# A change to a kernel

A Trainium2 kernel in raw Bass. Each change is traced through the code before it is run; then its result is given, and at the end why.

## The inputs

From the reference program:

~~~python
D_MODEL = 2048
BATCH = 1
SEQ = 256
DEPTH = 1
CHUNK = 64
QUERY_BLOCK = 128
SB_HEADS = 8
SB_HEAD_DIM = 128
MLA_HEADS = 8
MLA_NOPE_DIM = 128
MLA_ROPE_DIM = 64
MLA_V_DIM = 128
MLA_Q_RANK = 768
MLA_KV_RANK = 512
N_BRANCHES = 2
D_FF = -(-8 * D_MODEL // (3 * 256)) * 256
ROPE_THETA = 10000.0
NORM_EPS = 1e-6
NEG_INF = -1e30
SB_WIDTH = SB_HEADS * SB_HEAD_DIM
MLA_QK_DIM = MLA_NOPE_DIM + MLA_ROPE_DIM
IN_WIDTHS = [SB_WIDTH, SB_WIDTH, SB_WIDTH, MLA_Q_RANK, MLA_KV_RANK, MLA_ROPE_DIM, N_BRANCHES * D_MODEL]
D_IN = int(sum(IN_WIDTHS))
IN_OFFSETS = [int(o) for o in np.cumsum(IN_WIDTHS)[:-1]]
DEPTH_2 = 2
GRID_W = 64
N_MIXERS = 2
BLOCK_Q = 128
CHUNK_2 = 128
RMS_EPS = 1e-6
LN_EPS = 1e-5
A_HEADS = 16
A_KV_HEADS = 4
A_HEAD_DIM = D_MODEL // A_HEADS
A_GROUP = A_HEADS // A_KV_HEADS
A_WIDTH = A_HEADS * A_HEAD_DIM
A_KV_WIDTH = A_KV_HEADS * A_HEAD_DIM
A_IN = 2 * A_WIDTH + 2 * A_KV_WIDTH
R_HEADS = 8
R_QK_DIM = D_MODEL // R_HEADS
R_V_DIM = 2 * R_QK_DIM
def setup_inputs(seed=0):
    out = dict(first_inputs(seed))
    for name, value in second_inputs(seed + 1).items():
        if name != "x":
            out[name + "_2"] = value
    return out
def setup_inputs(seed=0):
    import zlib
    import numpy as np
    out = dict(_drawn_inputs(seed))
    spreads = {}
    factors = {'q_norm': 2.935, 'attn_q_gain_2': 8.0, 'attn_k_gain_2': 8.0}
    for name, (base, spread) in spreads.items():
        noise = np.random.default_rng([zlib.crc32(name.encode()), seed]).standard_normal(out[name].shape)
        drawn = base * np.exp(spread * noise) if base else spread * noise
        out[name] = __import__('jax').numpy.asarray(drawn.astype(out[name].dtype))
    for name, factor in factors.items():
        out[name] = (out[name] * factor).astype(out[name].dtype)
    return out
~~~

## The kernel

This version passes the check below. Parts that the changes do not touch are left out, as marked.

~~~python
from contextlib import ExitStack
import numpy as np
import concourse.bass as bass
from concourse import mybir
F32, F32R, I32 = mybir.dt.float32, mybir.dt.float32r, mybir.dt.int32
ALU = mybir.AluOpType
ACT = mybir.ActivationFunctionType
AX = mybir.AxisListType
ds = bass.ds
P = 128
T = 2
TOK = T * P
D = 2048
DK = D // P
# ... lines 15 to 26 left out
R = 4
UE = 1024
CW = 512
UNITS = {}
# ... lines 31 to 34 left out
    UNITS[_name] = _n
# ... lines 36 to 40 left out
def at_least(eng, sem, value):
    if not (isinstance(value, int) and value <= 0):
        eng.wait_ge(sem, value)
def repeat(eng, n, body, own=None, last=False):
# ... lines 45 to 49 left out
    end = n - 1 if last else n
# ... lines 51 to 63 left out
        self.eng, self.sem = eng, sem
# ... lines 65 to 86 left out
def slot_of(base, i, per):
    return base % R, base // R + i * (per // R), base + i * per
def build(nc, x, xT, positions, g_pre, w_in, b_gate, g_lat, w_uq, w_ukv, w_o_sb, w_o_mla, w_out, g_post_mix,
# ... lines 90 to 93 left out
    with ExitStack() as ctx:
# ... lines 95 to 97 left out
        def place(name, shape, dt, offset):
            n = 4
            for s in shape[1:]:
                n *= s
            assert offset + n <= lo_end + size, (name, offset + n - lo_end, size)
            return nc.alloc_sbuf_tensor_at(name, shape, dt, offset=offset)
# ... lines 104 to 110 left out
        raw = put("raw", [P, R, UE], F32)
        whi = put("whi", [P, R, UE], F32R)
        wlo = put("wlo", [P, R, UE], F32R)
# ... lines 114 to 124 left out
        gffn_c = put("gffn_c", [P, DK], F32)
# ... lines 126 to 146 left out
        h0 = -(-top[0] // 512) * 512
        h = place("h", [P, T, D], F32, h0)
        K = 1024
# ... lines 150 to 164 left out
        W = h0 + 86 * K
# ... lines 166 to 175 left out
        bias_t = place("bias_t", [P, CW], F32, W + 22 * K)
# ... lines 177 to 186 left out
        gt = place("gt", [P, 2, T, CW], F32, h0 + 16 * K)
        mixT = place("mixT", [P, DK, TOK], F32, h0 + 24 * K)
        osh1 = place("osh1", [P, 4, TOK], F32R, h0 + 40 * K)
        osl1 = place("osl1", [P, 4, TOK], F32R, h0 + 44 * K)
        gbc1 = place("gbc1", [P, D], F32, W)
        tmp1 = place("tmp1", [P, D], F32, W + 8 * K)
# ... lines 193 to 195 left out
        gbc2 = place("gbc2", [P, D], F32, h0 + 68 * K)
        tmp2 = place("tmp2", [P, D], F32, h0 + 76 * K)
        aqT = place("aqT", [P, A_H + A_KV, TOK], F32, h0 + 16 * K)
        av = place("av", [P, T, CW], F32, h0 + 36 * K)
        agT = place("agT", [P, DK, TOK], F32, h0 + 40 * K)
# ... lines 201 to 210 left out
        obuf = place("obuf", [P, T, CW], F32, h0 + 84 * K)
        sqt = place("sqt", [P, T, CW], F32, h0 + 88 * K)
# ... lines 213 to 224 left out
        onorm = place("onorm", [P, 2, T, R_V], F32, h0 + 68 * K)
        rgT = place("rgT", [P, 32, TOK], F32, h0 + 76 * K)
        rt = place("rt", [P, CW], F32, h0 + 108 * K)
# ... lines 228 to 233 stand in the diff
        whole = [acc[:].rearrange("p a b c -> p (a b c)"), aux[:].rearrange("p a c -> p (a c)")]
        names = {}
        def sem(name):
            if name not in names:
                names[name] = ctx.enter_context(nc.semaphore(name))
            return names[name]
        landed = [sem(f"weights_landed{s}") for s in range(R)]
        hi_done, lo_done, used = sem("hi_done"), sem("lo_done"), sem("unit_used")
        consts, act_own, dve_own = sem("consts"), sem("act_own"), sem("dve_own")
        block = ctx.enter_context(nc.Block())
        @block.sync
        def _(sp):
            def load(base, i, per, src, width):
                slot, turn, n = slot_of(base, i, per)
                at_least(sp, lo_done, n - R + 1)
                if width == UE:
                    dst = raw[:, slot]
                else:
                    dst = raw[:, slot, 0:2 * width].rearrange("p (k n) -> p k n", k=2)
                sp.dma_start(dst, src).then_inc(landed[slot], 16)
            def chunk(base, i, per, w, units, col, width=CW, row0=0):
# ... lines 255 to 257 left out
            def rows(name, n_kt, w):
                def body(i):
                    for k in range(2):
                        for half in range(2):
                            load(UNITS[name] + 2 * k + half, i, 4,
                                 w[ds(i * 2 * P + k * P, P), half * UE:(half + 1) * UE], UE)
                repeat(sp, n_kt // 2, body)
            repeat(sp, 4, lambda i: chunk(UNITS["qk"], i, 8, w_in, 8, i * CW))
            for c in range(3):
                chunk(UNITS["lat"] + 8 * c, 0, 8, w_in, 8, 3072 + c * 448, 448)
            for c in range(2):
                chunk(UNITS["v"] + 8 * c, 0, 8, w_in, 8, 2048 + c * CW)
            for c in range(4):
                chunk(UNITS["uq"] + 3 * c, 0, 4, w_uq, 3, c * 384, 384)
            for c in range(4):
                chunk(UNITS["ukv"] + 2 * c, 0, 4, w_ukv, 2, c * CW)
            def gate(i):
                chunk(UNITS["gate"], i, 8, w_in, 8, i * CW + 4416)
            repeat(sp, 8, gate)
            def mix(i):
                chunk(UNITS["mix"], i, 8, w_o_sb, 4, i * CW)
                chunk(UNITS["mix"] + 4, i, 8, w_o_mla, 4, i * CW)
            repeat(sp, 4, mix)
            rows("out", DK, w_out)
            def up(i):
                chunk(UNITS["up"], i, 16, w_gate_up, 8, i * CW)
                chunk(UNITS["up"] + 8, i, 16, w_gate_up, 8, i * CW + D_FF)
            repeat(sp, 11, up)
            rows("down", 44, w_down)
            repeat(sp, 3, lambda i: [chunk(UNITS["aqkv"] + 8 * c, i, 16, a_w_in, 8, i * 1024 + c * CW) for c in range(2)])
            repeat(sp, 4, lambda i: chunk(UNITS["ag"], i, 8, a_w_in, 8, i * CW + 3072))
            rows("aout", DK, a_w_out)
            def ret(i):
                cols = [i * CW, i * CW + 2048, i * 1024 + 4096, i * 1024 + 4608, i * 1024 + 8192, i * 1024 + 8704]
                for c, col in enumerate(cols):
                    chunk(UNITS["ret"] + 8 * c, i, 48, r_w_in, 8, col)
            repeat(sp, 4, ret)
            rows("rout", 32, r_w_out)
            for n in range(4 * T):
                t, cols = n // 4, slice(n % 4 * CW, (n % 4 + 1) * CW)
# ... lines 298 to 301 left out
        def _(pool):
# ... lines 303 to 306 left out
            bring("consts", [(ident[:], c_ident), (gffn_c[:], g_ffn), (glat_c[:], g_lat),
                             (pos_i[:], positions), (invf[:], c_invf.partition_broadcast(P))])
            bring("masks", [(mask_raw[:, 0:P], c_ntri), (mask_raw[:, P:2 * P], c_nones),
                            (mask_raw[:, 2 * P:5 * P], c_mask_sb), (mask_raw[:, 5 * P:9 * P], c_mask_mla)])
# ... lines 311 to 331 stand in the diff
                              (dist[:, 0], c_dist_f.rearrange("(t p) n -> p t n", p=P)),
                              (dist[:, 1], c_dist_b.rearrange("(t p) n -> p t n", p=P)),
                              (lg[:], r_decay.partition_broadcast(P))])
            pool.wait_ge(sem("dve_stage"), DVE_STAGE["ret_end"])
            bring("gains_in", [(lng2[:, 0], ln_gain[1].partition_broadcast(P)), (lng2[:, 1], ln_bias[1].partition_broadcast(P))])
            pool.wait_ge(sem("gains_in"), 96)
            for b in range(4):
                cols = slice(b * CW, (b + 1) * CW)
# ... lines 340 to 344 left out
        def _(pe):
# ... lines 346 to 349 left out
            def unit(base, i, per, pair, kt0, restart=None, sh=xh, sl=xl, width=CW):
                slot, turn, n = slot_of(base, i, per)
                pe.wait_ge(lo_done, n + 1)
                for k in range(2):
                    for t in range(T):
                        tok = slice(t * P, (t + 1) * P)
                        last = three(acc[:, pair, t, 0:width], sh[:, kt0 + k, tok], sl[:, kt0 + k, tok],
                                     whi[:, slot, k * width:(k + 1) * width], wlo[:, slot, k * width:(k + 1) * width],
                                     start=k == 0 and kt0 in (0, restart), stop=False)
                last.then_inc(used, 1)
# ... lines 360 to 365 left out
            def rows(name, n_kt, sh, sl, free, turned):
                def by_tile(i):
                    for t in range(T):
                        tok = slice(t * P, (t + 1) * P)
                        for half in range(2):
                            if i == 0 and t == 0:
                                free(half)
                            for c in range(2):
                                cols = slice(c * CW, (c + 1) * CW)
                                for k in range(2):
                                    slot, turn, n = slot_of(UNITS[name] + 4 * i + 2 * k + half, 0, 4)
                                    if t == 0 and c == 0:
                                        pe.wait_ge(sem(name + "_stage"), i * 2 + k + 1)
                                        pe.wait_ge(lo_done, n + 1)
                                    buf = (2 * i + k) % 4
                                    last = three(banks[4 * t + 2 * half + c], sh[:, buf, tok], sl[:, buf, tok],
                                                 whi[:, slot, cols], wlo[:, slot, cols], start=i == 0 and k == 0, stop=False)
                                    if t == 1 and c == 1 and k == 0:
                                        last.then_inc(used, half + 1)
                                if (t, half, c) == (1, 1, 1):
                                    last.then_inc(used, 1)
                                elif i:
                                    last.then_inc(sem("bank_done"), 1)
                        if i == 0 and t == 0:
                            turned()
                def body(i):
                    for k in range(4):
                        pe.wait_ge(sem(name + "_stage"), i * 4 + k + 3)
                        for half in range(2):
                            slot, turn, n = slot_of(UNITS[name] + 4 + 2 * k + half, i, 8)
                            pe.wait_ge(lo_done, n + 1)
# ... lines 397 to 403 left out
                            last.then_inc(used, 1)
# ... lines 405 to 493 left out
            for c in range(4):
# ... lines 495 to 500 left out
                for u in range(2):
                    slot, turn, n = slot_of(UNITS["ukv"] + 2 * c + u, 0, 4)
                    pe.wait_ge(lo_done, n + 1)
# ... lines 504 to 509 left out
                    last.then_inc(used, 1)
# ... lines 511 to 629 left out
            rows("out", DK, osh1, osl1, lambda half: pe.wait_ge(sem(f"mix_free{half}"), 4), mix_turned)
            def turn_tile(t, done, name):
                for b in range(4):
                    pe.wait_ge(sem(done), 4 * t + b + 1)
# ... lines 634 to 637 left out
            def first_units(name, phase, done):
                turn_tile(0, done, name)
                for t in range(T):
                    if t == 1:
                        turn_tile(1, done, name)
# ... lines 643 to 655 stand in the diff
            def up_turn(j):
                pe.wait_ge(sem("up_dve"), j + 1)
                at_least(pe, sem("up_cpA"), j)
                at_least(pe, sem("up_cpD"), j)
                turn_blocks(s0, 4).then_inc(sem("up_tr"), 1)
            first_units("ffn", "up", "mixer_done")
            def up(i):
                first = isinstance(i, int) and i == 0
                at_least(pe, sem("up_act"), i)
                for u in range(4 if first else 0, 16):
# ... lines 666 to 669 left out
                    unit(UNITS["up"] + u, i, 16, u // 8, 2 * (u % 8))
                    if u == 3 and not (isinstance(i, int) and i == 0):
                        up_turn(i - 1)
            repeat(pe, 11, up)
# ... lines 674 to 677 left out
            rows("down", 44, osh2, osl2, lambda half: pe.wait_ge(sem("up_dve" if half else "up_act"), 11), up_turned)
            first_units("a", "aqkv", "ffn_done")
# ... lines 680 to 684 left out
            def a_q(i):
                for c in range(2):
# ... lines 687 to 689 left out
                    for u in range(4 if first else 0, 8):
                        if first and u in (4, 6):
                            pe.wait_ge(sem("a_xlo"), u // 2 + 5)
                        unit(UNITS["aqkv"] + 8 * c + u, i, 16, c, 2 * u)
# ... lines 694 to 696 left out
            for c in range(4, 6):
                pe.wait_ge(sem("a_evA"), c - 1)
                pe.wait_ge(sem("a_evD"), c - 1)
                for u in range(8):
                    unit(UNITS["aqkv"] + 8 * c + u, 0, 8, c % 2, 2 * u)
# ... lines 702 to 801 left out
            def ret(i):
                first = isinstance(i, int) and i == 0
                for c in range(6):
                    at_least(pe, sem("r_evA"), i * 6 + c - 1)
                    at_least(pe, sem("r_evD"), i * 6 + c - 1)
                    for u in range(4 if first and c == 0 else 0, 8):
                        if first and c == 0 and u in (4, 6):
                            pe.wait_ge(sem("r_xlo"), u // 2 + 5)
                        unit(UNITS["ret"] + 8 * c + u, i, 48, c % 2, 2 * u)
# ... lines 811 to 828 left out
            repeat(pe, 4, ret)
# ... lines 830 to 840 left out
        def _(act):
            own = Own(act, act_own)
            A = nc.scalar.activation
            def split(base, i, per):
                slot, turn, n = slot_of(base + R, i, per)
# ... lines 846 to 853 stand in the diff
                    act.wait_ge(used, i * 8 + UNITS[name] + 2 * kt0 - 6)
                else:
                    act.wait_ge(used, UNITS[name] - 8)
                A(sh[:, kt0 % 4], src[:, kt] if isinstance(kt, int) else src[:, ds(kt, 1)].squeeze(1),
                      ACT.Copy).then_inc(sem(name + "_sthi"), 1)
            def rows(name, n_kt, src, sh, turned):
                base = UNITS[name]
                turned()
                for u in range(4):
                    split(base + u, 0, 4)
                for kt in (4, 5):
                    stage(name, src, sh, kt)
                def body(i, more=True):
                    for k in range(4):
                        for half in range(2):
                            split(base + 4 + 2 * k + half, i, 8)
                        if more or k < 2:
                            stage(name, src, sh, 6 + k, i)
                repeat(act, (n_kt - 4) // 4 - 1, body)
                body((n_kt - 4) // 4 - 1, more=False)
            pieces = [0, 2, 4, 8, 12, DK]
# ... lines 875 to 887 left out
            for u in range(R):
                split(u - R, 0, R)
# ... lines 890 to 899 left out
            def ev(name, c, pair, base, dst, scale, src=None):
                act.wait_ge(used, base)
# ... lines 902 to 976 left out
            for c in range(4):
# ... lines 978 to 983 left out
                act.wait_ge(used, UNITS["ukv"] + 2 * (c + 1))
# ... lines 985 to 1015 left out
            def gate_bias(i):
                act.dma_start(bias_t[:], b_gate[ds(i * CW, CW)].partition_broadcast(P)).then_inc(sem("bias_in"), 16)
# ... lines 1018 to 1090 left out
            def mix(i):
                first = isinstance(i, int) and i == 0
                for u in range(8):
                    split(UNITS["mix"] + u, i, 8)
# ... lines 1095 to 1097 left out
                    if u == 0:
                        act.wait_ge(sem("gate_out"), 16 * (7 if first else 8))
                        at_least(act, sem("mix_dve"), i)
                        for b in range(2):
                            src = gates_dram[:, ds(i * CW + b * D, CW)].rearrange("(t p) n -> p t n", p=P)
# ... lines 1103 to 1113 left out
            rows("out", DK, mixT, osh1, mix_turned)
            def bank_ready(name, end, b):
                if b < 7:
                    act.wait_ge(sem("bank_done"), BANKED[name] + b + 1)
                else:
                    act.wait_ge(used, end)
            def squares(name, end, b):
                bank_ready(name, end, b)
                if b >= 4:
                    act.wait_ge(sem("ss_banks"), BANKED[name] // 7 * 8 + b - 3)
                A((s0, s1)[b % 4 // 2][:, b % 2], banks[b], ACT.Square,
                  accum_out=ssum[:, b:b + 1]).then_inc(sem("ss_banks"), 1)
            def hi_of_tile(name, t, b, gain=None):
                act.wait_ge(sem(name + "_tr"), 4 * t + b + 1)
                src, dst = banks[4 * t + b], xh[:, 4 * b:4 * b + 4, t * P:(t + 1) * P]
                if gain is None:
                    last = A(dst, src.rearrange("p (k n) -> p k n", k=4), ACT.Copy)
                else:
# ... lines 1132 to 1152 stand in the diff
                    act.wait_ge(sem("ss_ffn") if t else sem("ss_banks"), 2 if t else 8)
                    for half in range(2):
                        A((s0, s1)[half][:].rearrange("p a b -> p (a b)"), h[:, t, half * 1024:(half + 1) * 1024], ACT.Square,
# ... lines 1156 to 1159 left out
            def up(i):
                for u in range(16):
                    split(UNITS["up"] + u, i, 16)
                    if u == 14 and isinstance(i, int) and i == 10:
                        for kt in range(4):
                            stage("down", actT, osh2, kt)
# ... lines 1166 to 1169 left out
                    if u == 7:
                        if isinstance(i, int) and i == 0:
                            act.wait_ge(sem("dve_stage"), DVE_STAGE["r2"])
                        act.wait_ge(used, i * 16 + UNITS["up"] + 8)
# ... lines 1174 to 1176 left out
            repeat(act, 11, up, last=True)
            def up_turned():
                up_cp(10)
# ... lines 1180 to 1186 stand in the diff
                A(s0[:, 0], acc[:, pair, 0], ACT.Copy).then_inc(sem("a_evA"), 1)
            def a_sq(c):
                act.wait_ge(sem("a_evA"), c + 1)
# ... lines 1190 to 1194 left out
            def a_q(i):
                for c in range(2):
                    for u in range(8):
                        split(UNITS["aqkv"] + 8 * c + u, i, 16)
                    if not (isinstance(i, int) and i == 0 and c == 0):
                        a_cp(i * 2 + c - 1)
                    a_ev(i * 2 + c, c, i * 16 + 8 * (c + 1) + UNITS["aqkv"])
                    a_sq(i * 2 + c)
            repeat(act, 2, a_q)
            for c in range(4, 6):
                for u in range(8):
                    split(UNITS["aqkv"] + 8 * c + u, 0, 8)
                a_cp(c - 1)
                if c == 4:
                    a_ev(c, 0, UNITS["aqkv"] + 40)
                    a_sq(c)
                else:
                    act.wait_ge(used, UNITS["aqkv"] + 48)
# ... lines 1213 to 1230 left out
            def ag_silu(g, pair):
                act.wait_ge(used, g * 8 + UNITS["ag"] + 8)
                at_least(act, sem("ag_gated"), g)
                A(s0[:], acc[:, pair], ACT.Silu).then_inc(sem("ag_silu"), 1)
            def ag(i):
                for c in range(2):
# ... lines 1237 to 1252 left out
                    for u in range(8):
                        split(UNITS["ag"] + 8 * c + u, i, 16)
                        if c == 1 and u == 6 and isinstance(i, int) and i == 1:
                            for kt in range(4):
                                stage("aout", agT, osh3, kt)
# ... lines 1258 to 1268 left out
            ag_silu(3, 1)
            def ag_turned():
                ag_cp(3, aux[:, 0])
# ... lines 1272 to 1278 stand in the diff
                A(lg[:], lg[:], ACT.Ln, scale=-1.0, bias=1.0).then_inc(sem("act_stage"), 1)
            def r_ev(i, c):
                act.wait_ge(used, i * 48 + 8 * (c + 1) + UNITS["ret"])
# ... lines 1282 to 1307 left out
            def ret(i):
                first = isinstance(i, int) and i == 0
                for c in range(6):
                    for u in range(8):
                        split(UNITS["ret"] + 8 * c + u, i, 48)
# ... lines 1313 to 1332 left out
            repeat(act, 4, ret, last=True)
# ... lines 1334 to 1339 left out
            for b in range(4):
                cols = slice(b * CW, (b + 1) * CW)
                A(h[:, 0, cols], h[:, 0, cols], ACT.Identity, scale=rs_y[:, 0:1], bias=shift[:, 0:1]).then_inc(sem("scaled"), 1)
        @block.vector
        def _(dve):
            own = Own(dve, dve_own)
            V = nc.vector
            def f32(x_):
                return x_.bitcast(F32)
            def flat(x_):
                return x_.rearrange("p a b -> p (a b)")
            def at(t_, n):
                return t_[:, n] if isinstance(n, int) else t_[:, ds(n, 1)].squeeze(1)
            def split(base, i, per):
                slot, turn, n = slot_of(base + R, i, per)
# ... lines 1355 to 1362 stand in the diff
                if kt0 >= 4:
                    dve.wait_ge(used, i * 8 + UNITS[name] + 2 * kt0 - 6)
                else:
                    dve.wait_ge(used, UNITS[name] - 8)
                V.tensor_tensor(sl[:, kt0 % 4], at(src, kt), f32(sh[:, kt0 % 4]), ALU.subtract).then_inc(sem(name + "_stage"), 1)
            def rows(name, n_kt, src, sh, sl, turned):
                base = UNITS[name]
                turned()
                for u in range(4):
                    split(base + u, 0, 4)
                for kt in (4, 5):
                    stage(name, src, sh, sl, kt)
                def body(i, more=True):
                    for k in range(4):
                        for half in range(2):
                            split(base + 4 + 2 * k + half, i, 8)
                        if more or k < 2:
                            stage(name, src, sh, sl, 6 + k, i)
                repeat(dve, (n_kt - 4) // 4 - 1, body)
                body((n_kt - 4) // 4 - 1, more=False)
# ... lines 1383 to 1405 left out
            def x_lo(k):
                dve.wait_ge(sem("x_hi"), k + 1)
                V.scalar_tensor_tensor(xl[:, k], xT_raw[:, k], gpre_c[:, k:k + 1], f32(xh[:, k]),
                                       ALU.mult, ALU.subtract).then_inc(sem("x_split"), 1)
            for u in range(R):
                split(u - R, 0, R)
# ... lines 1412 to 1419 left out
            def ev(name, dst, src, scale, done):
                dve.wait_ge(used, done)
# ... lines 1422 to 1494 left out
            def lat_lo(blocks):
                for b in blocks:
                    dve.wait_ge(sem("lat_hi"), b // 2 * 2 + 2)
                    V.scalar_tensor_tensor(latTl[:, b], aux[:, b // 2 % 4, (b % 2) * TOK:(b % 2 + 1) * TOK],
                                           glat_c[:, b:b + 1], f32(latTh[:, b]), ALU.mult, ALU.subtract).then_inc(sem("lat_lo"), 1)
            for c in range(2):
                for u in range(8):
# ... lines 1502 to 1506 left out
                    if c == 0 and u == 7:
                        lat_lo(range(8, 10))
                        dve.wait_ge(sem("act_stage"), ACT_STAGE["kr_hi"])
                        V.tensor_tensor(krl[:], aux[:, 1, 0:TOK], f32(krh[:]), ALU.subtract).then_inc(sem("kr_lo"), 1)
# ... lines 1511 to 1528 left out
            for c in range(4):
# ... lines 1530 to 1533 left out
                dve.wait_ge(used, UNITS["ukv"] + 2 * (c + 1))
# ... lines 1535 to 1554 left out
            def sb_rest(n, hi):
                dve.wait_ge(sem(hi), n + 1)
                if hi == "sb_hi":
                    dve.wait_ge(sem("sb_L"), n + 1)
                V.tensor_tensor(sbl[:], sbt[:], f32(sbh[:]), ALU.subtract).then_inc(sem("sb_split"), 1)
            def sb_out(n):
                dve.wait_ge(sem("sb_yh"), n + 1)
                V.tensor_tensor(two(yTl, n * 2), aux[:, 2:4, 0:TOK], f32(two(yTh, n * 2)), ALU.subtract).then_inc(sem("sb_y"), 1)
            def gate_ev(i, pair, done):
                dve.wait_ge(sem("bias_in"), 16 * (i + 1) if isinstance(i, int) else i * 16 + 16)
                at_least(dve, sem("gate_out"), i * 16)
                dve.wait_ge(used, done)
# ... lines 1567 to 1593 left out
            def mla_stage(n, hh, i):
# ... lines 1595 to 1599 left out
                V.tensor_tensor(mql[:, hh, 3].rearrange("p (t d) -> p t d", t=T),
                                vm[:, :, ds(n, 1)].squeeze(2) if not isinstance(n, int) else vm[:, :, n],
                                f32(mqh[:, hh, 3]).rearrange("p (t d) -> p t d", t=T), ALU.subtract).then_inc(sem("mla_stage"), 1)
# ... lines 1603 to 1611 left out
            def mla_pl(n):
                dve.wait_ge(sem("mla_ph"), n + 1)
                V.tensor_tensor(flat(mpl[:]), aux[:, 1], f32(flat(mph[:])), ALU.subtract).then_inc(sem("mla_pl"), 1)
            def mla_out(n):
                dve.wait_ge(sem("mla_yh"), n + 1)
                V.tensor_tensor(at(yTl, n + 8), aux[:, 2, 0:TOK], f32(at(yTh, n + 8)), ALU.subtract).then_inc(sem("mla_y"), 1)
# ... lines 1618 to 1641 left out
            def mix(i):
                for u in range(8):
                    split(UNITS["mix"] + u, i, 8)
# ... lines 1645 to 1656 left out
                dve.wait_ge(used, i * 8 + UNITS["mix"] + 8)
# ... lines 1658 to 1667 left out
            rows("out", DK, mixT, osh1, osl1, mix_turned)
            def bank_ready(name, end, b):
                if b < 7:
                    dve.wait_ge(sem("bank_done"), BANKED[name] + b + 1)
                else:
                    dve.wait_ge(used, end)
            def lo_of_tile(name, t, b, gain=None):
                dve.wait_ge(sem(name + "_xhi"), 4 * t + b + 1)
                src, tok = banks[4 * t + b], slice(t * P, (t + 1) * P)
                if gain is None:
                    last = V.tensor_tensor(xl[:, 4 * b:4 * b + 4, tok], src.rearrange("p (k n) -> p k n", k=4),
                                           f32(xh[:, 4 * b:4 * b + 4, tok]), ALU.subtract)
                else:
                    for k in range(4):
                        kt = 4 * b + k
# ... lines 1683 to 1694 stand in the diff
                        if t == 1 and b:
# ... lines 1696 to 1701 stand in the diff
                    for b in range(4):
                        V.scalar_tensor_tensor(cols(h[:, t], b), cols(tmp, b), rs_y[:, t:t + 1], cols(h[:, t], b),
                                               ALU.mult, ALU.add).then_inc(sem(done), 1)
                for b in range(4):
# ... lines 1706 to 1712 stand in the diff
                own.step(V.tensor_scalar(rs_v[:, 0:2], ssum[:, 0:2], 1.0 / D, EPS, ALU.mult, ALU.add))
                rsqrt(2)
                own.step(V.tensor_copy(r2[:], rs_y[:, 0:2]))
# ... lines 1716 to 1719 left out
            def up(i):
                for u in range(16):
                    split(UNITS["up"] + u, i, 16)
                    if u == 14 and isinstance(i, int) and i == 10:
                        for kt in range(4):
                            stage("down", actT, osh2, osl2, kt)
# ... lines 1726 to 1729 left out
                dve.wait_ge(used, i * 16 + UNITS["up"] + 16)
# ... lines 1731 to 1734 left out
            repeat(dve, 11, up, last=True)
            def up_turned():
                up_cp(10)
                dve.wait_ge(sem("up_cpA"), 11)
# ... lines 1739 to 1745 stand in the diff
                own.mark(V.tensor_tensor(cgs[:, 2 * w], ctab[:, 0], gain.broadcast_to([P, T, HD]), ALU.mult))
                for q in range(4):
                    other = q ^ 1
                    own.mark(V.tensor_tensor(cgs[:, 2 * w + 1, :, 32 * q:32 * q + 32], ctab[:, 1, :, 32 * q:32 * q + 32],
                                             gain[:, :, 32 * other:32 * other + 32].broadcast_to([P, T, 32]), ALU.mult))
            own.wait()
            def a_ev(c, pair, done):
                dve.wait_ge(used, done)
                V.tensor_copy(s0[:, 1], acc[:, pair, 1]).then_inc(sem("a_evD"), 1)
            def heads_rotate(dst, tmp, src, cos, sin, heads, quarter):
                n = 4 * quarter
                dv, sv = (x_.rearrange("p (h d) -> p h d", h=heads) for x_ in (dst, src))
                tv = tmp.rearrange("p (h d) -> p h d", h=heads)
# ... lines 1759 to 1765 left out
                return V.tensor_tensor(dst, dst, tmp, ALU.add)
# ... lines 1767 to 1784 left out
            def a_part(base, i, per, c, skip_cp, w):
                for u in range(8):
                    split(base + u, i, per)
# ... lines 1788 to 1793 left out
            def a_q(i):
                for c in range(2):
                    n = i * 2 + c
                    if c == 0 and isinstance(i, int) and i == 0:
                        for u in range(8):
                            split(UNITS["aqkv"] + u, 0, 16)
                    else:
                        a_part(UNITS["aqkv"] + 8 * c, i, 16, n, False, 0)
# ... lines 1802 to 1807 left out
            dve.wait_ge(used, UNITS["aqkv"] + 48)
            V.tensor_copy(av[:, 1], acc[:, 1, 1]).then_inc(sem("a_evD"), 1)
            def ag_q(n, e):
                dve.wait_ge(sem("ag_qh"), n + 1)
                V.tensor_tensor(aql[:, e % 2], at(aqT, n), f32(aqh[:, e % 2]), ALU.subtract).then_inc(sem("ag_q"), 1)
# ... lines 1813 to 1818 left out
            def ag_pl(n):
                dve.wait_ge(sem("ag_ph"), n + 1)
                V.tensor_tensor(flat(apl[:]), aux[:, 2], f32(flat(aph[:])), ALU.subtract).then_inc(sem("ag_pl"), 1)
# ... lines 1822 to 1836 left out
            def ag(i):
                for c in range(2):
# ... lines 1839 to 1843 left out
                    V.tensor_tensor(kvl[:, c, 0], at(aqT, g + 16), f32(kvh[:, c, 0]), ALU.subtract)
                    V.tensor_tensor(kvl[:, c, 1].rearrange("p (t d) -> p t d", t=T), av[:, :, ds(g * HD, HD)],
                                    f32(kvh[:, c, 1]).rearrange("p (t d) -> p t d", t=T),
                                    ALU.subtract).then_inc(sem("ag_kv"), 1)
                    for u in range(8):
                        split(UNITS["ag"] + 8 * c + u, i, 16)
                        if c == 1 and u == 6 and isinstance(i, int) and i == 1:
                            for kt in range(4):
                                stage("aout", agT, osh3, osl3, kt)
# ... lines 1853 to 1875 left out
            rows("aout", DK, agT, osh3, osl3, ag_turned)
            def add_layer_norm(product, end, tab, done, name=None):
                def cols(x_, b):
                    return x_[:, b * CW:(b + 1) * CW]
                def added(t, b):
                    bank_ready(product, end, 4 * t + b)
                    own.mark(V.scalar_tensor_tensor(cols(h[:, t], b), cols(h[:, t], b), float(ALPHA), banks[4 * t + b],
                                                    ALU.mult, ALU.add))
# ... lines 1884 to 1889 stand in the diff
                        dve.wait_ge(dve_own, ready)
                        own.mark(V.bn_stats(stats[:, t, b], cols(h[:, t], b)))
                    if t == 1 and name:
                        lo_of_tile(name, 0, 3)
# ... lines 1894 to 1901 left out
                    rsqrt_one(t, lambda b: own.mark(V.scalar_tensor_tensor(
                        cols(h[:, t], b), cols(h[:, t], b), mv[:, t, 0:1], cols(tab[:, 0], b), ALU.subtract, ALU.mult)))
                    for b in range(4):
                        V.scalar_tensor_tensor(cols(h[:, t], b), cols(h[:, t], b), rs_y[:, t:t + 1], cols(tab[:, 1], b),
                                               ALU.mult, ALU.add).then_inc(sem(done), 1)
# ... lines 1907 to 1910 left out
            add_layer_norm("aout", UNITS["ret"], lng1, "attn_done", "r")
            def r_ev(i, c):
                dve.wait_ge(used, i * 48 + 8 * (c + 1) + UNITS["ret"])
# ... lines 1914 to 1918 left out
                elif c < 4:
                    dve.wait_ge(sem("r_evA"), i * 6 + c + 1)
                    V.tensor_tensor(rvl[:, c - 2], acc[:, c % 2], f32(rvh[:, c - 2]), ALU.subtract).then_inc(sem("r_evD"), 1)
# ... lines 1922 to 1939 left out
            def r_qlo(n, which):
                for b in range(2):
                    dve.wait_ge(sem("r_qhi"), n * 2 + b + 1)
                    V.tensor_tensor(flat(rql[:, which, 2 * b:2 * b + 2]), aux[:, b],
                                    f32(flat(rqh[:, which, 2 * b:2 * b + 2])), ALU.subtract).then_inc(sem("r_qlo"), 1)
# ... lines 1945 to 1948 left out
            def r_plo(n, hh):
                dve.wait_ge(sem("r_ph"), n + 1)
                V.tensor_tensor(ptl[:, hh], dmat[:, hh], f32(pth[:, hh]), ALU.subtract).then_inc(sem("r_pl"), 1)
# ... lines 1952 to 1969 left out
            def ret(i):
# ... lines 1971 to 2074 left out
~~~

## The check

Each version is built for the chip and then run in the instruction-level simulator with its race detector on. The run must end, and the outputs must be finite and agree with the reference within bounds. A version can fail by a data race, a semaphore race, a deadlock, NaN or inf, wrong values, a read of memory that it has not written, or a refusal by the build. The simulator fills memory that was never written with NaN and refuses most reads of bytes that still belong to an earlier tile.

## Change 1, to the kernel above

~~~diff
--- before.py
+++ after.py
@@ -228,6 +228,24 @@
         osh4 = place("osh4", [P, 4, TOK], F32R, h0 + 16 * K)
         osl4 = place("osl4", [P, 4, TOK], F32R, h0 + 20 * K)
         lng2 = place("lng2", [P, 2, D], F32, h0 + 32 * K)
+        apart = {}
+        def set_apart(first, places):
+            for j, at_kb in enumerate(places):
+                apart[first + j] = place(f"apart{first + j}", [P, 2, UE], F32R, h0 + at_kb * K)
+        set_apart(UNITS["up"], (102, 16, 24, 32))
+        set_apart(UNITS["aqkv"], (24, 32, 40, 48))
+        set_apart(UNITS["ret"], (88, 96, 40, 48))
+        def halves(slot, n):
+            if isinstance(n, int) and n in apart:
+                return apart[n][:, 0], apart[n][:, 1]
+            return whi[:, slot], wlo[:, slot]
+        def used_first(n):
+            if isinstance(n, int):
+                if n in apart:
+                    return 0
+                if n - R in apart:
+                    return n - 2 * R + 1
+            return n - R + 1
         acc = ctx.enter_context(nc.psum_tensor("acc", [P, 2, T, CW], F32))
         aux = ctx.enter_context(nc.psum_tensor("aux", [P, 4, CW], F32))
         banks = [acc[:, 0, 0], acc[:, 0, 1], acc[:, 1, 0], acc[:, 1, 1], aux[:, 0], aux[:, 1], aux[:, 2], aux[:, 3]]
@@ -311,21 +329,14 @@
             pool.wait_ge(sem("dve_stage"), DVE_STAGE["mla_end"])
             pool.dma_start(h[:], x.rearrange("(t p) n -> p t n", p=P)).then_inc(sem("x_again"), 16)
             bring("gains_in", [(gbc1[:], g_post_mix.partition_broadcast(P))])
-            def lo_between(phase):
-                for u in range(4):
-                    slot, turn, n = slot_of(UNITS[phase] + u, 0, R)
-                    pool.wait_ge(hi_done, n + 1)
-                    nc.gpsimd.tensor_tensor(wlo[:, slot], raw[:, slot], whi[:, slot].bitcast(F32),
-                                            ALU.subtract).then_inc(lo_done, 1)
-            lo_between("up")
+            pool.wait_ge(used, UNITS["up"])
             bring("gains_in", [(gbc2[:], g_post_ffn.partition_broadcast(P))])
-            lo_between("aqkv")
+            pool.wait_ge(used, UNITS["aqkv"])
             bring("tables_in", [(gtab[:, 0], a_q_gain.partition_broadcast(P)), (gtab[:, 1], a_k_gain.partition_broadcast(P)),
                               (ctab[:, 0], c_cos_a.rearrange("(t p) n -> p t n", p=P)),
                               (ctab[:, 1], c_sin_a.rearrange("(t p) n -> p t n", p=P))])
             pool.wait_ge(sem("dve_stage"), DVE_STAGE["attn_end"])
             bring("gains_in", [(lng1[:, 0], ln_gain[0].partition_broadcast(P)), (lng1[:, 1], ln_bias[0].partition_broadcast(P))])
-            lo_between("ret")
             pool.wait_ge(sem("attn_done"), 5)
             bring("tables_in", [(rcs[:, 0], c_cos_r.rearrange("(t p) n -> p t n", p=P)),
                               (rcs[:, 1], c_sin_r.rearrange("(t p) n -> p t n", p=P)),
@@ -643,13 +654,14 @@
                     tok = slice(t * P, (t + 1) * P)
                     for u in range(4):
                         slot, turn, n = slot_of(UNITS[phase] + u, 0, 4)
+                        hi, lo = halves(slot, n)
                         if t == 0:
                             pe.wait_ge(lo_done, n + 1)
                         if u % 2 == 0:
                             pe.wait_ge(sem(name + "_xlo"), 4 * t + u // 2 + 1)
                         for k in range(2):
                             last = three(acc[:, 0, t], xh[:, 2 * u + k, tok], xl[:, 2 * u + k, tok],
-                                         whi[:, slot, k * CW:(k + 1) * CW], wlo[:, slot, k * CW:(k + 1) * CW],
+                                         hi[:, k * CW:(k + 1) * CW], lo[:, k * CW:(k + 1) * CW],
                                          start=u == 0 and k == 0, stop=False)
                         if t == 1:
                             last.then_inc(used, 1)
@@ -846,8 +858,8 @@
                 if isinstance(n, int) and n >= N_UNITS:
                     return
                 act.wait_ge(landed[slot], 16 * (turn + 1))
-                at_least(act, used, n - R + 1)
-                A(whi[:, slot], raw[:, slot], ACT.Copy).then_inc(hi_done, 1)
+                at_least(act, used, used_first(n))
+                A(halves(slot, n)[0], raw[:, slot], ACT.Copy).then_inc(hi_done, 1)
             def stage(name, src, sh, kt0, i=0):
                 kt = i * 4 + kt0
                 if kt0 >= 4:
@@ -1132,21 +1144,19 @@
                     for k in range(4):
                         last = A(dst[:, k], src[:, k * P:(k + 1) * P], ACT.Copy, scale=gain[:, 4 * b + k:4 * b + k + 1])
                 last.then_inc(sem(name + "_xhi"), 1)
-            def between(product, name, phase, gain=None, normed=True):
-                for b in range(8 if normed else 0):
-                    squares(product, UNITS[phase], b)
-                    if b == 5:
-                        split(UNITS[phase] - R, 0, R)
-                if not normed:
-                    split(UNITS[phase] - R, 0, R)
-                split(UNITS[phase] - R + 1, 0, R)
+            def between(product, n_kt, name, phase, gain=None, normed=True):
+                act.wait_ge(sem(product + "_stage"), n_kt)
                 for b in range(4):
-                    hi_of_tile(name, 0, b, gain)
-                    if b < 2:
-                        split(UNITS[phase] - R + b + 2, 0, R)
-                for b in range(4):
-                    hi_of_tile(name, 1, b, gain)
-            between("out", "ffn", "up", gffn_c)
+                    split(UNITS[phase] - R + b, 0, R)
+                    if normed:
+                        squares(product, UNITS[phase], b)
+                if normed:
+                    for b in range(4, 8):
+                        squares(product, UNITS[phase], b)
+                for t in range(T):
+                    for b in range(4):
+                        hi_of_tile(name, t, b, gain)
+            between("out", DK, "ffn", "up", gffn_c)
             def h_squares():
                 for t in range(T):
                     act.wait_ge(sem("mixer_done"), 4 * t + 4)
@@ -1180,7 +1190,7 @@
                 act.wait_ge(sem("up_cpA"), 11)
                 act.wait_ge(sem("up_cpD"), 11)
             rows("down", 44, actT, osh2, up_turned)
-            between("down", "a", "aqkv")
+            between("down", 44, "a", "aqkv")
             def a_ev(c, pair, done):
                 act.wait_ge(used, done)
                 at_least(act, sem("a_rot"), c)
@@ -1272,7 +1282,7 @@
                 act.wait_ge(sem("ag_cpA"), 4)
                 act.wait_ge(sem("ag_cpD"), 4)
             rows("aout", DK, agT, osh3, ag_turned)
-            between("aout", "r", "ret", normed=False)
+            between("aout", DK, "r", "ret", normed=False)
             def log_decays():
                 act.wait_ge(sem("tables_in"), 144)
                 own.step(A(lg[:], lg[:], ACT.Exp, scale=-float(np.log(2.0))))
@@ -1355,8 +1365,9 @@
                 if isinstance(n, int) and n >= N_UNITS:
                     return
                 dve.wait_ge(hi_done, n + 1)
-                at_least(dve, used, n - R + 1)
-                V.tensor_tensor(wlo[:, slot], raw[:, slot], f32(whi[:, slot]), ALU.subtract).then_inc(lo_done, 1)
+                at_least(dve, used, used_first(n))
+                hi, lo = halves(slot, n)
+                V.tensor_tensor(lo, raw[:, slot], f32(hi), ALU.subtract).then_inc(lo_done, 1)
             def stage(name, src, sh, sl, kt0, i=0):
                 kt = i * 4 + kt0
                 dve.wait_ge(sem(name + "_sthi"), kt + 1)
@@ -1683,12 +1694,14 @@
                         last = V.scalar_tensor_tensor(xl[:, kt, tok], src[:, k * P:(k + 1) * P], gain[:, kt:kt + 1],
                                                       f32(xh[:, kt, tok]), ALU.mult, ALU.subtract)
                 last.then_inc(sem(name + "_xlo"), 1)
-            def add_normed(n_before, name, gain_row, tmp, done, gain=None):
+            def add_normed(product, n_before, name, phase, gain_row, tmp, done, gain=None):
                 def cols(x_, b):
                     return x_[:, b * CW:(b + 1) * CW]
                 for t in range(T):
                     for b in range(4):
-                        dve.wait_ge(sem("ss_banks"), n_before + 4 * t + b + 1)
+                        if t == 0:
+                            split(UNITS[phase] - R + b, 0, R)
+                        bank_ready(product, UNITS[phase], 4 * t + b)
                         if t == 1:
                             dve.wait_ge(sem(done), b + 1)
                         own.mark(V.tensor_tensor(cols(tmp, b), banks[4 * t + b], cols(gain_row, b), ALU.mult))
@@ -1696,6 +1709,7 @@
                             lo_of_tile(name, 0, b - 1, gain)
                     if t == 1:
                         lo_of_tile(name, 0, 3, gain)
+                    dve.wait_ge(sem("ss_banks"), n_before + 4 * t + 4)
                     own.step(V.tensor_reduce(rs_t[:, 8 + t:9 + t], ssum[:, 4 * t:4 * t + 4], AX.X, ALU.add))
                     own.step(V.tensor_scalar(rs_v[:, t:t + 1], rs_t[:, 8 + t:9 + t], 1.0 / D, EPS, ALU.mult, ALU.add))
                     rsqrt_one(t, lambda b: None)
@@ -1706,7 +1720,7 @@
                     lo_of_tile(name, 1, b, gain)
             dve.wait_ge(sem("x_again"), 16)
             dve.wait_ge(sem("gains_in"), 16)
-            add_normed(0, "ffn", gbc1, tmp1, "mixer_done", gffn_c)
+            add_normed("out", 0, "ffn", "up", gbc1, tmp1, "mixer_done", gffn_c)
             def ffn_norm():
                 dve.wait_ge(sem("ss_ffn"), 4)
                 own.step(V.tensor_tensor(ssum[:, 0:2], ssum[:, 8:12:2], ssum[:, 9:13:2], ALU.add))
@@ -1739,7 +1753,7 @@
                 dve.wait_ge(sem("up_cpD"), 11)
             rows("down", 44, actT, osh2, osl2, up_turned)
             dve.wait_ge(sem("gains_in"), 32)
-            add_normed(8, "a", gbc2, tmp2, "ffn_done")
+            add_normed("down", 8, "a", "aqkv", gbc2, tmp2, "ffn_done")
             dve.wait_ge(sem("tables_in"), 64)
             for w in range(2):
                 gain = gtab[:, w:w + 1]
@@ -1884,6 +1898,8 @@
                     return own.now()
                 for t in range(T):
                     for b in range(4):
+                        if t == 0 and name:
+                            split(end - R + b, 0, R)
                         ready = added(t, b)
                         if t == 1 and b and name:
                             lo_of_tile(name, 0, b - 1)
~~~

### Trace

**Step 1. Inventory.**
- Hunk 1: twelve `apart` tiles `[P, 2, UE]` F32R of 8 KiB, four per phase for "up", "aqkv" and "ret"; helpers `halves` and `used_first`.
- Hunk 2 (pool): `lo_between` goes. Waits on `used` at `UNITS["up"]` and `UNITS["aqkv"]` come before the `gbc2` and table DMAs. Nothing replaces it for "ret".
- Hunk 3 (PE): `first_units` reads weights through `halves`.
- Hunk 4 (ACT `split`): destination `halves(...)[0]`, `used` bound from `used_first`.
- Hunk 5 (ACT `between`): waits for `product_stage >= n_kt`, then four splits interleaved with `squares` 0..3, then `squares` 4..7, then the turned tiles. Hunks 6 and 7 update the calls.
- Hunk 8 (DVE `split`): both halves, same bound.
- Hunk 9 (DVE `add_normed`): four splits at t = 0; each bank read waits on `bank_ready` instead of `ss_banks`; one `ss_banks` wait before the reduce. Hunks 10 and 11 update the calls.
- Hunk 12 (DVE layer norm): a split before each `added` at t = 0.

**Step 2. Space and overlap, "up".** Offsets from h0 are 102..110, 16..24, 24..32 and 32..40 KiB. The end, 110, equals the end of `rt` (108 + 2), which already fits. `gbc1` is 86..94 and `tmp1` 94..102, so both stay clear. `mixT` is 24..40: do the new copies overwrite it while "out" is still staged from it? ACT first waits `out_stage >= 16`. DVE raises that in `stage` after reading `mixT`, and only after `out_sthi`, which ends ACT's read. `osh1` and `osl1` are 40..48, outside. `gt` (16..24) was consumed while `mixT` was made. `bias_t` (108..110) belongs to the gate phase. No overlap is live.

**Step 3. "aqkv" and "ret" overlap.** "aqkv" takes 24..56. The declarations of `actT`, `osh2` and `osl2` are left out; `down_stage >= 44` covers staging reads of `actT`, while the place of `osh2` cannot be checked. Could `aqT` (16..36) be written while PE reads these units? Its copies follow a chunk evaluation at `used >= UNITS["aqkv"] + 8`, past all four units. "ret" takes 88..104 and 40..56; `agT` (40..56) is covered by `aout_stage >= 16`. `rgT` (76..108) belongs to the later ret output. The places of `osh3`, `rcs` and `dist` are left out.

**Step 4. Slot arithmetic.** `rows("out")` has body index 2 last, so its splits end at n = out + 8 + 16 + 7 = out + 31 = up - 1. The new splits have n = up..up+3, without gap or repeat. For n = up + 4, `whi[slot]` was last read by unit up - 4. `used_first` gives n - 8 + 1 = up - 3, exactly that unit's count. For n = up + 8, n - R is not in `apart`, so the bound is up + 5, unit up + 4 finished. For "down", body index 9 ends at 8 + 72 + 7 = 87 of 88 units, so the join holds there too. A symbolic i in the later trips takes the ordinary bound, which is right beyond the first trip; the body of `repeat` is left out, but `first` tests an integer i of 0.

**Step 5. Does the start of a phase deadlock?** SP loads raw for unit up + b after `lo_done >= up + b - 3`, reached by DVE's last splits in `rows`. ACT's `out_stage >= 16` comes from DVE's stages, also before `add_normed`. ACT copies and raises `hi_done` to up + 1; DVE split 0 follows. ACT's split 1 stands behind `squares(0)`, which needs `bank_done` from PE, and PE needs only units up to up - 1. PE then needs `mixer_done`, which needs `ss_banks >= 4`; ACT has no wait on DVE among its eight squares. The chain moves. For "aout" ACT issues four splits, and DVE takes one before each `added`; this moves as well.

**Step 6. Semaphores.** `lo_done` was raised by pool and DVE in turn; now DVE alone raises it, in unit order. `hi_done` is raised by ACT alone. Pool's new waits on `used` are monotone thresholds raised by PE alone. The removed pool waits protected `wlo`, which pool no longer writes. `gbc2` (68..76) is loaded once product "out" has finished and misses the named "out" buffers.

**Step 7. PSUM readers of the product banks.** The old DVE line was `dve.wait_ge(sem("ss_banks"), n_before + 4 * t + b + 1)`. ACT raises `ss_banks` on the completion of `A(..., banks[b], ACT.Square, ...)`, so DVE read bank b after ACT had finished with it. The new line is `bank_ready(product, UNITS[phase], 4 * t + b)`. For "out", t = 0, b = 0, that is `bank_done >= BANKED + 1`, the very condition ACT waits for in `squares`. Is there any other edge between the two reads?

DVE's previous instruction is split 0, waiting for `hi_done >= up + 1`. ACT raises that before `squares(0)`, so it orders nothing after the Square. For b = 1, DVE waits `hi_done >= up + 2`. ACT issues that split behind `squares(0)`, but nothing covers `squares(1)`. The only `ss_banks` wait now stands after all four multiplies. Thus `V.tensor_tensor(cols(tmp, 0), banks[0], ...)` and the Square on `banks[0]` are unordered, on all 128 partitions of one 2 KiB bank.

**Step 8. Do they meet in time?** `out_stage` reaches 16 when the last stage is written, while PE still has product work before `bank_done` moves. ACT and DVE can finish split 0 meanwhile, and the same increment then releases both. Each reads 512 columns, 0.4 to 0.5 us of streaming, so overlap is natural.

**Step 9. Is read against read harmless?** The Trainium skill, in its PSUM page, says no: any two different engines on one bank and quadrant collide, ScalarE read with VectorE read included, with error status and mostly wrong data. The surrounding code orders such pairs: `lo_of_tile` waits `_xhi`, `lat_lo` waits `lat_hi`, `mla_pl` waits `mla_ph`, and `a_ev` gives ACT and DVE different banks.

**Step 10. Other bank users.** At t = 1, DVE waits `mixer_done >= b + 1`, which follows `ss_banks >= 4` only, so Squares of banks 4..7 are not ordered with those multiplies either. PE's transposes into banks 0..3 follow `mixer_done` and hence `ss_banks >= 4`; those into 4..7 follow 8, and both are covered. The layer norm has no Square (`normed=False`), so it is clear.

**Step 11. Weighing.** Relocation, slot bounds and wait order hold on the printed lines. The fault is the lost order between ACT's Square and DVE's multiply on one PSUM bank, first met at bank 0 after product "out". The data are only read, so the one doubt is whether the detector counts two reads as a bank conflict. The expected failure is a PSUM bank conflict.

Verdict before the run: it fails with a data race (chance of passing: 30 in 100).

### Result

The version failed with a data race.

~~~text
PsumBankConflict: PSUM bank conflict (core 0): DVE READ(acc) and the earlier Activation READ(acc) both use PSUM bank 0, partitions 0-31, and nothing orders them: the earlier instruction is Activation instruction #465 and engine DVE is only synchronized with Activation instructions through #464.
Prior Instruction I-11080 : ACT Activation wait:S[bank_done]>=1 out=[dt.float32@s0_54_set:[[1024, 128], [1, 512]], dt.float32@ssum_70_set:[[16, 128], [1, 1]]] in=[dt.float32@acc_set:[[2048, 128], [1, 512]], 0, 1, 0] func=ActivationFunctionType.Square  update:S[ss_banks]++1
Current Instruction I-14432 : DVE TensorTensor wait:S[bank_done]>=1 out=[dt.float32@tmp1_127_set:[[2048, 128], [1, 512]]] in=[dt.float32@acc_set:[[2048, 128], [1, 512]], dt.float32@gbc1_126_set:[[2048, 128], [1, 512]]] op=AluOpType.mult  update:S[dve_own]++1
~~~

## Trying a fix

Step 7 found this: I-14432 (multiply into `tmp1`) and I-11080 (Square) both wait only for `bank_done` >= 1 on bank 0. DVE's synchronization ends at Activation #464, one short of Square #465. The per-bank `ss_banks` wait must return, covering banks 4 to 7 and "down".

~~~diff
--- before.py
+++ after.py
@@ -1702,5 +1702,5 @@
                         if t == 0:
                             split(UNITS[phase] - R + b, 0, R)
-                        bank_ready(product, UNITS[phase], 4 * t + b)
+                        dve.wait_ge(sem("ss_banks"), n_before + 4 * t + b + 1)
                         if t == 1:
                             dve.wait_ge(sem(done), b + 1)
~~~

Square b raises `ss_banks` to n_before + b + 1 on completion, so each multiply follows the Square on its bank, in both products. No cycle appears: ACT issues split b before Square b, and its Squares wait for PE and ACT only. Space and counts are unchanged. The remaining risk is a hidden overlap of the `apart` tiles with tiles whose places are left out, mainly in "aqkv" and "ret"; the printed lines favour a pass. Chance of passing: 77 in 100.

The patched version failed with a semaphore race.

~~~text
SemaphoreRace: Pool (I-1721) increments semaphore 117:gains_in from 16 to 32 and is not ordered after DVE (I-14429)'s wait for it >= 16, which can be met by Pool (I-1719) (incremented it to 16) and also by this update: on hardware the wait may pass after either.
~~~

### A second try, on top of the first

The bank conflict of the first try no longer shows; its cause held, and a fault that it hid appears. Pool's I-1719, the `gbc1` load, raises `gains_in` to 16, and I-1721, the `gbc2` load, raises it to 32. DVE's I-14429 waits for 16 before `add_normed("out", ...)`. Formerly `lo_between("up")` held Pool until `hi_done` up + 4; ACT issued that split behind `hi_of_tile("ffn", 0, 1)`, hence behind `ffn_tr` 2 and `mixer_done` 2, which DVE raises after its wait. Hunk 2 put `used` at `UNITS["up"]` there, which orders Pool after PE only. A Pool wait on `mixer_done` restores the order. The next `gains_in` load follows `attn_end`, likely raised after DVE's wait for 32; the later `tables_in` loads follow `attn_done` 5, after its wait for 64.

~~~diff
--- before.py
+++ after.py
@@ -331,4 +331,5 @@
             bring("gains_in", [(gbc1[:], g_post_mix.partition_broadcast(P))])
             pool.wait_ge(used, UNITS["up"])
+            pool.wait_ge(sem("mixer_done"), 1)
             bring("gains_in", [(gbc2[:], g_post_ffn.partition_broadcast(P))])
             pool.wait_ge(used, UNITS["aqkv"])
~~~

DVE raises `mixer_done` only after its wait for `gains_in` at 16, so the increment to 32 is now ordered after that wait. DVE reaches it without `gbc2`, which it needs first for product "down", so Pool cannot close a cycle. DVE alone raises `mixer_done`, in order, and no count changes. The remaining risk is a later overlap of `apart` tiles with tiles at left-out places, or another order that `lo_between` supplied; a pass is likelier. Chance of passing: 75 in 100.

The patched version passed the check.

The run confirms that both orders together satisfy the check; it was not run on a chip. Both faults are cured. The load of `gbc2` now waits for DVE's first `mixer_done`; a Pool wait on `gains_in` at 16 would be enough. "orders Pool after PE only" is too narrow: PE waited for `out_stage`, raised by DVE. The placing of `attn_end` was a guess at left-out lines. The first try named an overlap of the `apart` tiles as the remaining risk; the order of the `gains_in` loads was still open too.

## Why change 1 failed

The Trainium skill's PSUM page gives the first rule: two engines on one bank and quadrant need an order, reads against reads included. The per-bank `ss_banks` wait supplied it before the change. On a chip, overlap raises `PSUM_COLLISION` (status 1004) and mostly returns wrong data to the readers. Here one increment can start both 512-column reads, so harm is likely; this was not run on a chip.

The second rule concerns a wait for at least a count. On a semaphore that DMAs raise, as here, an increment that the wait did not count must follow the wait, or follow the increments that it counted. The Trainium skill's DMA page shows why: completions of two DMAs in flight on one semaphore can together fill the count before the first has landed. `lo_between("up")` supplied that order through its wait on `hi_done`.

The trace in hindsight. The forecast was right, and by the real cause. Step 7 decided it.

Step 1 is false in its numbering: "Hunks 10 and 11 update the calls" and "Hunk 12 (DVE layer norm)". The diff has 13 hunks: 10 adds the late `ss_banks` wait, 11 and 12 update the calls, and 13 is the layer norm.

Step 6 missed the second fault. "The removed pool waits protected `wlo`" is not the whole of it, because they also held back the next load on `gains_in`. The step looked at the buffer of `gbc2` and not at its semaphore. Step 11 is therefore wrong that "wait order" holds apart from the lost PSUM order.

The result settles step 11's doubt: the detector counts two reads as a conflict. Step 10 goes too far with banks 4..7. At t = 1, b = 1, `lo_of_tile(name, 0, 0)` waits for `_xhi >= 1`, which ACT raises in `hi_of_tile`, behind all eight squares. The multiplies on banks 6 and 7 come after that wait, so only the pairs on banks 4 and 5 lacked an order. The failing run stopped before them; the patched version orders them by the per-bank `ss_banks` wait. Steps 2 and 3 rested partly on left-out lines for buffer contents and places.

To carry over. When a change swaps a wait on another engine's completion for a wait on the producer's semaphore, check whether that other engine reads or writes the same PSUM bank. Two readers on different engines need an order between them too. When a change removes a wait, check also which later increments it held back: a load that reuses a semaphore must stay behind the earlier wait on it, or behind the increments which that wait counts.
